# A change to a kernel

A Trainium2 kernel in raw Bass. Each change is traced through the code before it is run; then its result is given, and at the end why.

## The inputs

From the reference program:

~~~python
D_MODEL = 1024
BATCH = 1
SEQ = 256
DEPTH = 2
HEAD_DIM = 64
RET_HEADS = 4
RET_DK = 64
RET_DV = 128
DIL_HEADS = 4
SB_HEADS = 4
MIX_WIDTH = RET_HEADS * RET_DV + DIL_HEADS * HEAD_DIM + SB_HEADS * HEAD_DIM
IN_SIZES = (RET_HEADS * RET_DK, RET_HEADS * RET_DK, RET_HEADS * RET_DV, RET_HEADS * RET_DV,
            DIL_HEADS * HEAD_DIM, DIL_HEADS * HEAD_DIM, DIL_HEADS * HEAD_DIM,
            SB_HEADS * HEAD_DIM, SB_HEADS * HEAD_DIM, SB_HEADS * HEAD_DIM)
IN_WIDTH = sum(IN_SIZES)
D_FF = 2816
BLOCK = 128
RET_CHUNK = 128
WINDOWS = (128, 512, 2048)
DILATIONS = (1, 4, 16)
ROPE_THETA = 10000.0
ALPHA = (2.0 * DEPTH) ** 0.25
BETA = (8.0 * DEPTH) ** -0.25
LN_EPS = 1e-5
GN_EPS = 1e-6
FFN_RES = 0.5
N_MOD = 9
GRID_W = 64
CTX_LEN = 256
N_Q_HEADS = 8
N_KV_HEADS = 2
ATTN_WIDTH = N_Q_HEADS * HEAD_DIM
KV_WIDTH = N_KV_HEADS * HEAD_DIM
Q_BLOCK = 128
POOL_WINDOWS = (2, 4, 8, 16)
N_POOL_GROUPS = 4
POOL_GROUP_DIM = 128
CONV_WIDTH = D_MODEL
CONV_K = 3
def setup_inputs(seed=0):
    out = dict(first_inputs(seed))
    for name, value in second_inputs(seed + 1).items():
        if name != "x":
            out[name + "_2"] = value
    return out
def setup_inputs(seed=0):
    import zlib
    import numpy as np
    out = dict(_drawn_inputs(seed))
    spreads = {}
    factors = {'b_ada': 5.326,
     'ctx_2': 8.0,
     'c_ctx_2': 5.193,
     'b_mod_2': 8.0,
     'q_norm_g_2': 8.0,
     'k_norm_g_2': 8.0,
     'pool_scale_2': 8.0}
    for name, (base, spread) in spreads.items():
        noise = np.random.default_rng([zlib.crc32(name.encode()), seed]).standard_normal(out[name].shape)
        drawn = base * np.exp(spread * noise) if base else spread * noise
        out[name] = __import__('jax').numpy.asarray(drawn.astype(out[name].dtype))
    for name, factor in factors.items():
        out[name] = (out[name] * factor).astype(out[name].dtype)
    return out
~~~

## The kernel

This version passes the check below. Parts that the changes do not touch are left out, as marked.

~~~python
from contextlib import ExitStack
import numpy as np
import concourse.bass as bass
from concourse import mybir
F32 = mybir.dt.float32
R32 = mybir.dt.float32r
ALU = mybir.AluOpType
ACT = mybir.ActivationFunctionType
AX_X = mybir.AxisListType.X
P = 128
S = 256
TT = S // P
D = 1024
KC = D // P
FF = 2816
TILES = FF // P
# ... lines 17 to 46 left out
UT_TURNS = [0, 1, 3, 4, 5, 7, 9, 10, 11, 12]
ATT = [(DIL, 0), (STB, 0), (DIL, 1), (STB, 1), (RET, 0), (RET, 1)]
class Steps:
    def __init__(self, sem, names):
        self.s, self.names, self.next = sem, list(names), 0
    def at(self, name, inst=0):
        return inst * len(self.names) + self.names.index(name) + 1
# ... lines 54 to 104 left out
def build(nc, A, out):
    with ExitStack() as ctx:
        def sb(name, shape):
            return ctx.enter_context(nc.sbuf_tensor(name, shape, F32))
        def sem(name):
            return ctx.enter_context(nc.semaphore(name))
# ... lines 111 to 116 left out
        with nc.sbuf_tensor("below_parts", [P, 8, 2048], F32):
            with nc.sbuf_tensor("parts", [P, 17408], R32) as parts:
# ... lines 119 to 124 left out
        uT = sb("uT", [P, KC, S])
# ... lines 126 to 155 left out
        psum = ctx.enter_context(nc.psum_tensor("psum", [P, 8, 512], F32))
# ... lines 157 to 168 left out
        gu_hi = part(parts, 0, 2, 2, KC, P)
        gu_lo = part(parts, 4096, 2, 2, KC, P)
        d_hi = part(parts, 8192, 2, D)
        d_lo = part(parts, 10240, 2, D)
        u_hi = part(parts, 12288, KC, S)
        u_lo = part(parts, 14336, KC, S)
# ... lines 175 to 201 left out
        route = part(wm1, 1024, 4, S)
        w_router = part(mod_acc, 0, LAYERS, KC * EXPERTS)
        conv_w = part(mod_acc, 256, KC, 3)
        top8 = mod_acc[:, 300:308]
        conv_s = carve(0, 2, S + 2)
        conv_b = carve(600, 2, S)
        conv_c = carve(1200, 2, S)
        conv_z = carve(1800, 2, S)
        conv_yT = carve(3000, KC, S)
        xeT = carve(0, KC, EXPERTS * CAP)
        xe_now = carve(4096, KC, CAP)
        e_silu = carve(4352, S)
        e_h = carve(4608, S)
        e_hT = carve(4864, 2, P)
        R = carve(5120, D)
        G_now = carve(6144, TT, P)
        GT = carve(6400, S)
        sel = carve(6656, TT, EXPERTS * CAP)
        s_const = sem("constants_loaded")
        s_cvec = sem("conditions_loaded")
        pe_cols = sem("first_columns_in_psum")
        s_const2 = sem("constants2_loaded")
        s_x = sem("x_loaded")
        landed = [sem(f"landed{s}") for s in range(SLOTS)]
        first_landed = [sem(f"first_mod_landed{c}") for c in range(8)]
        mod_landed = [sem(f"mod_landed{s}") for s in range(2)]
        mod_freed = [sem(f"mod_freed{s}") for s in range(2)]
        bias_landed = sem("mod_bias_landed")
        odd_bias = sem("odd_mixer_bias_landed")
        zeroed = sem("zeroed")
        cond_sig = sem("cond_sigmoid")
        pe_mod = sem("mod_acc_summed")
        cond_made = sem("conditions")
        cond_set = sem("cond_now_set")
        mod_taken = sem("mod_taken")
        mod_stored = sem("mod_stored")
        hi_gu = sem("gate_up_high")
        hi_d = sem("down_high")
# ... lines 240 to 245 stand in the diff
        pe_down = sem("pe_down")
        cols_landed = sem("shift_scale_landed")
        cols_ready = sem("scale_plus_one")
        rows_landed = sem("gate_landed")
        gain_landed = sem("ln_gain_landed")
        lnb_landed = sem("ln_bias_landed")
        lnb_late = sem("last_ln_bias_landed")
        x_gained = sem("x_times_gain")
        x_biased = sem("x_plus_bias")
        acc_t0 = sem("first_token_tile_summed")
        pn_var = sem("norm_variance")
        pn_sqrt = sem("norm_sqrt")
        tr_first = sem("uT_first_tile")
        pn_x = sem("x_tok_tiles")
        s_ctx = sem("ctx_loaded")
        ctx_cols = sem("ctx_shift_scale_landed")
        qm_clean = sem("qm_zeroed_again")
        tr_pe = sem("turned_banks")
        tr_act = sem("uT_half_act")
        tr_dve = sem("uT_half_dve")
        s_out = sem("out_stored")
        m_pe = steps("mixer_pe", "p30 p31 p40 p41 p50 qk2 p51 qk3 p00 qk4 qk5 A0 p01 A1 B0 p10 C0 A2 B1 p11 C1 A3 B2 p20 C2 "
                     "qk0 qk1 B3 A4 C3 A5 C4 C5 p21 out".split())
        m_act = steps("mixer_act", "ev30 ev31 ev40 ev41 ev50 qk2 ev51 ev00 qk4 exp0 ev01 ln1 PT0 ev10 exp2 a1 ev11 PT2 ln3 "
                      "ev20 qk0 a3 gn_sqrt ev21 silu_g".split())
        m_dve = steps("mixer_dve", "rot1 qk3 qk5 max0 p0 na1 rot0 lk1 max2 s1 y0 am1 p2 y1 na3 lk3 y2 qk1 s3 r4 am3 r5 y3 "
                      "gn_var y".split())
        m2_pe = steps("mix2_pe", "c0 c1 p00 p01 p10 p11 p02 p12 kT q pool0 pool1 S0 S1 grp0 grp1 T0 S2".split()
                      + sum([([f"T{n + 1}"] if n < 15 else []) + [f"V{n}"] + ([f"S{n + 3}"] if n < 13 else [])
                             for n in range(16)], [])
                      + ["yT0", "yT1", "out"])
        m2_act = steps("mix2_act", "c0 c1 p00 p01 p10 p11 rms p02 p12 kT q e0 e1 grp0 grp1 PT0".split()
                       + sum([([f"e{n + 1}"] if n < 15 else []) + [f"PT{n}"] for n in range(1, 16)], []) + ["yT0"])
        m2_dve = steps("mix2_dve", ["sq", "rope", "q", "pool0", "pool1"] + [f"max{n}" for n in range(16)]
                       + ["y", "yT1"])
        cv_pe = steps("conv_pe", [f"f{fb}" for fb in range(KC)] + ["out"])
        cv_act = steps("conv_act", [f"f{fb}" for fb in range(KC)])
        cv_dve = steps("conv_dve", [f"f{fb}" for fb in range(KC)])
# ... lines 284 to 294 left out
        before = {}
# ... lines 296 to 306 left out
        def _(sp):
# ... lines 308 to 337 left out
            def step_weights(l, k, parity, j, used, between=lambda: None):
                names = ("ffn1_w_gate", "ffn1_w_up", "ffn1_w_down") if k == 0 else ("ffn2_w_gate", "ffn2_w_up", "ffn2_w_down")
                b = 3 * ((parity + k) % 2)
                sp.wait_ge(lo_gu, used)
# ... lines 342 to 345 left out
                between()
# ... lines 347 to 392 left out
            for g in (2, 0, 1, 3, 4):
                s = MIXIN_S[g]
                if g == 1:
                    sp.wait_ge(lo_gu, 1 + FFN_TILES)
# ... lines 397 to 431 left out
            for u in range(12):
                sp.wait_ge(e_pe.s, e_pe.at(slot_use(u), EXPERTS - 1))
                c0 = D * (u % 3) + 256 * (u // 3)
                sp.dma_start(part(W[:, u, :], 0, KC, 256), A["w_conv_in"][:, c0:c0 + 256]
# ... lines 436 to 522 left out
        def _(pe):
            ident = K["ident"]
            def mod_quarter(job, done, c, bank=6, first=None):
# ... lines 526 to 531 left out
                else:
                    pe.wait_ge(first_landed[4 * job + c], 16)
                w = W_mod[:, c % 2, :] if first is None else first_mod[4 * job + c]
                for kk in range(2):
                    for q in range(4):
                        ins = pe.matmul(psum[32 * q:32 * q + 32, bank, 0:256], cond_now[:, 2 * c + kk, :],
                                        part(w, 0, 2, D)[:, kk, 256 * q:256 * q + 256],
                                        start=(c == 0 and kk == 0), stop=(c == 3 and kk == 1), skip_group_check=True)
                ins.then_inc(mod_freed[c % 2], 1)
            def mod_sum(job, bank=6, acc=mod_acc):
                pe.wait_ge(mod_freed[1], job * 2 + 2)
                pe.wait_ge(mod_taken, job)
                for q in range(4):
                    ins = pe.matmul(psum[32 * q:32 * q + 32, bank, 0:256], K["ones"][:, 0:32], acc[:, 256 * q:256 * q + 256],
                                    start=True, stop=True, skip_group_check=True)
                ins.then_inc(pe_mod, 1)
            def turn(src, ready):
                for b in range(4):
                    for q in range(2):
                        for t in range(TT):
                            if b == 0 and q == 0:
                                pe.wait_ge(*ready(t))
                            c = P * (2 * b + q)
                            ins = pe.transpose(psum[:, 4 + b, S * q + P * t:S * q + P * t + P], src[:, t, c:c + P], ident[:, :])
                    ins.then_inc(tr_pe, 1)
            def turn_tile(ready, t):
                pe.wait_ge(pn_x, ready)
                for kc in range(KC):
                    c = P * (kc % 4)
                    ins = pe.transpose(psum[:, 4 + 2 * t + kc // 4, c:c + P], x_tok[:, t, P * kc:P * kc + P], ident[:, :])
                    if kc % 4 == 3:
                        ins.then_inc(tr_pe, 1)
            def turn_tiles(first):
                for t in range(TT):
                    turn_tile(first + t, t)
            def turned(inst):
                if inst in UT_TURNS:
                    pe.wait_ge(tr_first, 1 + UT_TURNS.index(inst))
                pe.wait_ge(tr_act, inst + 2)
# ... lines 571 to 584 stand in the diff
                                                stop=(n == 2 and kc == KC - 1))
                    ins.then_inc(pe_gu, 1)
                def down(t, i=0):
                    pe.wait_ge(lo_d, f0 + i * 4 + (t + 1))
                    pe.wait_ge(dve_h, f0 + i * 4 + (t + 1))
                    for tt in range(TT):
                        for n, (h_, w) in enumerate(((h_hi, d_hi), (h_hi, d_lo), (h_lo, d_hi))):
                            for h in range(2):
                                ins = pe.matmul(psum[:, 2 * tt + h, :], h_[:, t % 2, P * tt:P * tt + P],
                                                w[:, t % 2, 512 * h:512 * h + 512], start=(t == 0 and n == 0),
                                                stop=(t == TILES - 1 and n == 2), skip_group_check=True)
# ... lines 596 to 603 stand in the diff
                        gate_up(t + 1, i)
                        if t == 3:
                            mod_sum(l * JOBS_LAYER + i + (FIRST_JOBS + 2 * PAIRS * k))
                        down(t, i)
                down(TILES - 1)
                pe.wait_ge(mod_taken, l * JOBS_LAYER + (FIRST_JOBS + PAIRS + 2 * PAIRS * k))
            def times_rows(src, slots, between=lambda: None):
                at = []
                for tt in range(TT):
                    for kc in range(KC):
                        if tt == 0 and kc % 2 == 0:
                            at.append(slots(kc // 2))
                        w = part(W[:, at[kc // 2], :], 0, 2, D)
                        for h in range(2):
                            ins = pe.matmul(psum[:, 2 * tt + h, :], src[:, kc, P * tt:P * tt + P],
                                            w[:, kc % 2, 512 * h:512 * h + 512], start=(kc == 0), stop=(kc == KC - 1),
                                            skip_group_check=True)
                    if tt == 0:
                        ins.then_inc(acc_t0, 1)
                        between()
                return ins
            def mixer(l):
                def slot(u):
                    s = MIX_S[u]
                    n = STEPS // 2 + 2 if s < 3 else MIX_S[:u + 1].count(s)
                    pe.wait_ge(landed[s], (l * LAYER_FILLS[s] + n) * 16)
                    return s
                def project(g, t, bank):
                    for kc in range(KC):
                        u = 2 * MIX_GROUPS.index(g) + kc // 4
                        s = slot(u) if kc % 4 == 0 else MIX_S[u]
                        ins = pe.matmul(psum[:, bank, :], uT[:, kc, P * t:P * t + P],
                                        part(W[:, s, :], 0, 4, 512)[:, kc % 4, :], start=(kc == 0), stop=(kc == KC - 1))
                    ins.then_inc(m_pe.sig(f"p{g}{t}"), 1)
                def row_sum(n):
                    mod_sum(l * JOBS_LAYER + (FIRST_JOBS + PAIRS + n), MIX_BANK[n], mix_acc[n])
                def heads_turned(g, bank):
                    kind, hb = g // 2, g % 2
                    for n, col in enumerate((QCOL[kind], KCOL[kind])):
# ... lines 643 to 658 left out
                def second(b):
# ... lines 660 to 666 left out
                    else:
                        pe.wait_ge(m_dve.s, m_dve.at(f"lk{b}", l))
                        for hh in range(2):
                            lk = stb_z[:, hh, :]
                            pe.matmul(bk[:, hh, 0:3 * P], K["later"][:, :], lk, start=True, stop=False, skip_group_check=True)
                            ins = pe.matmul(bk[:, hh, P:S], K["ones"][:, :], lk[:, S:3 * P], start=False, stop=True,
                                            skip_group_check=True)
# ... lines 674 to 726 left out
                pe.wait_ge(m_act.s, m_act.at("ev01", l))
                project(1, 1, 1)
                pe.wait_ge(mod_taken, l * JOBS_LAYER + (FIRST_JOBS + 2 * PAIRS - 2))
                values(1)
                scores(3)
                second(2)
                pe.wait_ge(m_act.s, m_act.at("ev10", l))
                project(2, 0, 0)
                pe.wait_ge(m_dve.s, m_dve.at("y0", l))
                values(2)
                pe.wait_ge(m_dve.s, m_dve.at("rot0", l))
                heads_turned(0, 4)
                heads_turned(1, 5)
                pe.wait_ge(m_act.s, m_act.at("ev11", l))
                row_sum(3)
                second(3)
                pe.wait_ge(m_act.s, m_act.at("qk0", l))
                pe.wait_ge(m_dve.s, m_dve.at("qk1", l))
                scores(4)
                pe.wait_ge(m_dve.s, m_dve.at("y1", l))
                values(3)
                scores(5)
                pe.wait_ge(m_act.s, m_act.at("ev20", l))
                pe.wait_ge(mod_taken, l * JOBS_LAYER + (FIRST_JOBS + 2 * PAIRS - 1))
                values(4)
                values(5)
                project(2, 1, 4)
                turn(y_tok, lambda t: (m_dve.s, m_dve.at("y", l)))
                turned(l * 4 + 2)
                times_rows(uT, lambda u: slot(MIX_IN_USES + u), lambda: row_sum(4)).then_inc(m_pe.sig("out"), 1)
            for job in range(FIRST_JOBS):
                for c in range(4):
                    mod_quarter(job, job, c, bank=job, first=job)
            pe.wait_ge(s_const, 16 * len(CONSTS))
            for job in range(FIRST_JOBS):
                pe.wait_ge(mod_taken, job + 1)
                for h in range(2):
                    ins = pe.matmul(psum[:, 2, 8 * job + h:8 * job + 8:2], first_row[job][:, P * h:P * h + P], ident[:, 0:97:32],
# ... lines 765 to 778 stand in the diff
            def in_slot(phase, s):
                pe.wait_ge(landed[s], slot_landed(phase, s))
                return s
            for t in range(TT):
                turn_tile(13 + t, t)
                s = in_slot("in", MIXIN_S[2]) if t == 0 else MIXIN_S[2]
                if t == 0:
                    pe.wait_ge(pn_var, 11)
                for kc in range(KC):
                    ins = pe.matmul(psum[:, t, 0:256], ctx_uT[:, kc, P * t:P * t + P], part(W[:, s, :], 0, KC, 256)[:, kc, :],
                                    start=(kc == 0), stop=(kc == KC - 1))
                ins.then_inc(m2_pe.sig(f"c{t}"), 1)
            turned(9)
            for t, b in ((0, 0), (0, 1), (1, 0), (1, 1), (0, 2), (1, 2)):
                if t == 0 and b < 2:
                    pe.wait_ge(m2_act.s, m2_act.at(f"c{b}"))
                for n, g in enumerate(((0, 1), (2,), (3, 4))[b]):
                    s = in_slot("in", MIXIN_S[g]) if t == 0 else MIXIN_S[g]
                    for kc in range(KC):
                        ins = pe.matmul(psum[:, 3 * t + b, 256 * n:256 * n + 256], uT[:, kc, P * t:P * t + P],
                                        part(W[:, s, :], 0, KC, 256)[:, kc, :], start=(kc == 0), stop=(kc == KC - 1))
                ins.then_inc(m2_pe.sig(f"p{t}{b}"), 1)
            pe.wait_ge(m2_act.s, m2_act.at("p12"))
            pe.wait_ge(m2_dve.s, m2_dve.at("rope"))
            for n, src in enumerate((ctx_kv[:, 0, 0:P], ctx_kv[:, 1, 0:P], proj2[:, 0, 512:640], proj2[:, 1, 512:640])):
                ins = pe.transpose(psum[:, 4, P * n:P * n + P], src, ident[:, :])
            ins.then_inc(m2_pe.sig("kT"), 1)
            for j in range(4):
                for t in range(TT):
                    c = S * (j % 2) + P * t
                    ins = pe.transpose(psum[:, 5 + j // 2, c:c + P], proj2[:, t, P * j:P * j + P], ident[:, :])
            ins.then_inc(m2_pe.sig("q"), 1)
            pe.wait_ge(s_const2, 16 * len(CONSTS2))
            for i in range(2):
                for g in (2 * i, 2 * i + 1):
                    for t in range(TT):
                        ins = pe.matmul(psum[:, 2 + i, S * (g % 2):S * (g % 2) + S], proj2[:, t, 768 + P * g:768 + P * g + P],
                                        pool_c[:, g, t, :], start=(t == 0), stop=(t == TT - 1))
                ins.then_inc(m2_pe.sig(f"pool{i}"), 1)
# ... lines 818 to 860 left out
            times_rows(uT, lambda u: in_slot("out", MIXOUT_S[u])).then_inc(m2_pe.sig("out"), 1)
            def experts(layer):
                for t in range(TT):
                    for kc in range(KC):
                        ins = pe.matmul(psum[:, 4, EXPERTS * t:EXPERTS * t + EXPERTS], uT[:, kc, P * t:P * t + P],
# ... lines 866 to 884 left out
                def expert(e, first):
                    E = e + EXPERTS * layer
                    pe.wait_ge(e_dve.s, e_dve.at("xG", E))
                    for kc in range(KC):
                        pe.wait_ge(landed[kc], e * 32 + slot_landed(f"moe{layer}", kc))
                        w = part(W[:, kc, :], 0, 2, 4, 256)
                        for q in range(4):
                            ins = pe.matmul(psum[32 * q:32 * q + 32, 4, :].rearrange("p (g n) -> p g n", g=2),
                                            xe_now[:, kc, :], w[:, :, q, :], start=(kc == 0), stop=(kc == KC - 1),
                                            skip_group_check=True)
# ... lines 895 to 911 left out
                    for c in range(KC):
# ... lines 913 to 915 left out
                        for q in range(4):
                            ins = pe.matmul(psum[32 * q:32 * q + 32, 6, 0:256], e_hT[:, c % 2, 32 * (c // 2):32 * (c // 2) + 32],
                                            part(W[:, s, :], 0, 2, D)[:, c % 2, 256 * q:256 * q + 256],
                                            start=(c == 0), stop=(c == KC - 1), skip_group_check=True)
# ... lines 920 to 926 left out
                    for tt in range(TT):
                        for h in range(2):
                            ins = pe.matmul(psum[:, 2 * tt + h, :], GT[:, P * tt:P * tt + P], R[:, 512 * h:512 * h + 512],
                                            start=first, stop=True, skip_group_check=True)
# ... lines 931 to 934 left out
            turn_tiles(15)
            turned(10)
            experts(0)
            turn_tiles(17)
            turned(11)
            for fb in range(KC):
                if fb >= 2:
                    pe.wait_ge(cv_dve.s, cv_dve.at(f"f{fb - 2}"))
                for n in range(3):
                    s = 3 * (fb // 2) + n
                    if fb % 2 == 0:
                        in_slot("cin", s)
                    o = psum[:, 4 + 2 * (fb % 2) + n // 2, S * (n % 2):S * (n % 2) + S]
                    for kc in range(KC):
                        ins = pe.matmul(o, part(W[:, s, :], 0, KC, 256)[:, kc, P * (fb % 2):P * (fb % 2) + P], uT[:, kc, :],
                                        start=(kc == 0), stop=(kc == KC - 1))
                ins.then_inc(cv_pe.sig(f"f{fb}"), 1)
            pe.wait_ge(cv_dve.s, cv_dve.at("f7"))
            times_rows(conv_yT, lambda u: in_slot("cout", u)).then_inc(cv_pe.sig("out"), 1)
            turn_tiles(19)
            turned(12)
            experts(1)
        @block.scalar
        def _(act):
            copy = ACT.Identity
            def mod_row(job, row=mod_out):
                act.wait_ge(mod_taken, job + 1)
                act.dma_start(mod_rows[ds(job, 1), :].rearrange("a (h n) -> (a h) n", h=4), row[0:97:32, :]
                              ).then_inc(mod_stored, 16)
            def turn(inst):
                for b in range(2):
                    act.wait_ge(tr_pe, inst * 4 + (b + 1))
                    for q in range(2):
                        ins = act.activation(uT[:, 2 * b + q, :], psum[:, 4 + b, S * q:S * q + S], copy)
                ins.then_inc(tr_act, 1)
            def turn_tiles(inst, s, split=False):
                act.wait_ge(tr_pe, inst * 4 + 3)
                for kc in range(KC // 2):
                    src = psum[:, 6, P * kc:P * kc + P]
# ... lines 974 to 996 stand in the diff
                fill0 = l * LAYER_FILLS[3 * q] + (0, (PAIRS + 2, PAIRS)[q])[k]
                return 3 * q, (fill0 + i + (t // 4 + 1)) * 16
            def high_gate_up(l, k, t, i=0):
                f0 = 1 + l * (2 * TILES) + k * TILES
                b, n = weights(l, k, t, i)
                if t % 2 == 0:
                    act.wait_ge(landed[b], n)
                    act.wait_ge(landed[b + 1], n)
                act.wait_ge(pe_gu, f0 + i * 4 + (t - 1) if t else max(f0 - 1, 1))
                for g in range(2):
                    ins = act.activation(gu_hi[:, t % 2, g, :, :],
                                         part(W[:, b + g, :], 0, KC, STEP)[:, :, P * (t % 2):P * (t % 2) + P], copy)
                ins.then_inc(hi_gu, 1)
            def ffn(l, k, then=None):
                f0 = 1 + l * (2 * TILES) + k * TILES
                def high_down(t, i=0):
                    b, n = weights(l, k, t, i)
                    if t % 2 == 0:
                        act.wait_ge(landed[b + 2], n)
                    act.wait_ge(pe_down, f0 + i * 4 + (t - 1) if t else f0)
                    act.activation(d_hi[:, t % 2, :], part(W[:, b + 2, :], 0, 2, D)[:, t % 2, :], copy
                                   ).then_inc(hi_d, 1)
                def silu(t, i=0):
                    act.wait_ge(pe_gu, f0 + i * 4 + (t + 1))
                    if t >= 1:
                        act.wait_ge(dve_h, f0 + i * 4 + (t - 1))
                    act.activation(silu_g[:, t % 2, :], psum[:, 4 + t % 2, 0:S], ACT.Silu).then_inc(act_silu, 1)
                high_down(0)
                silu(0)
                with act.Fori(0, PAIRS) as i:
                    for t in range(1, 5):
                        high_gate_up(l, k, t + 1, i)
                        high_down(t, i)
                        silu(t, i)
                        if t == 4:
                            mod_row(l * JOBS_LAYER + i + (FIRST_JOBS + 2 * PAIRS * k))
                high_down(TILES - 1)
                if then is not None:
# ... lines 1035 to 1038 left out
            def mixer(l):
                def evacuate(g, t, bank):
                    act.wait_ge(m_pe.s, m_pe.at(f"p{g}{t}", l))
                    act.activation(proj[:, t, 512 * g:512 * g + 512], psum[:, bank, :], copy).then_inc(m_act.sig(f"ev{g}{t}"), 1)
                def row_out(n):
                    mod_row(l * JOBS_LAYER + (FIRST_JOBS + PAIRS + n))
                def heads(g, bank):
# ... lines 1046 to 1048 left out
                    for hh in range(2):
                        rows_ = slice(64 * hh, 64 * hh + 64)
                        act.activation(qm[rows_, NH * kind + 2 * hb + hh, :], bk[rows_, 0:S], copy)
                    act.activation(kT[:, 2 * kind + hb, :], bk[:, S:2 * S], copy).then_inc(m_act.sig(f"qk{g}"), 1)
# ... lines 1053 to 1064 left out
                def p_turned(b):
                    act.wait_ge(m_pe.s, m_pe.at(f"B{b}", l))
                    act.activation(dil_pT, psum[:, 4 + 2 * (b % 2):6 + 2 * (b % 2), 0:3 * P], copy
# ... lines 1068 to 1070 left out
                    act.activation(att[b % 2], att[b % 2], ACT.Exp).then_inc(m_act.sig(f"a{b}"), 1)
                evacuate(3, 0, 4)
                evacuate(3, 1, 5)
                evacuate(4, 0, 6)
                evacuate(4, 1, 7)
                evacuate(5, 0, 4)
                heads(2, 6)
                row_out(0)
                evacuate(5, 1, 5)
                row_out(1)
                evacuate(0, 0, 0)
                heads(4, 6)
                row_out(2)
                exps(0)
                evacuate(0, 1, 1)
                logs(1)
                p_turned(0)
                evacuate(1, 0, 0)
                exps(2)
                stick(1)
                evacuate(1, 1, 1)
                p_turned(2)
                logs(3)
                act.wait_ge(m_pe.s, m_pe.at("C2", l))
                evacuate(2, 0, 0)
                heads(0, 4)
                stick(3)
                row_out(3)
                act.wait_ge(m_dve.s, m_dve.at("gn_var", l))
                act.activation(rstd[:, :], rstd[:, :], ACT.Sqrt).then_inc(m_act.sig("gn_sqrt"), 1)
                evacuate(2, 1, 4)
                act.drain()
                act.activation(proj[:, :, RG:RG + 512], proj[:, :, RG:RG + 512], ACT.Silu).then_inc(m_act.sig("silu_g"), 1)
                turn(l * 4 + 2)
            act.wait_ge(s_cvec, 16)
            act.activation(cvec[:, 1, :, :], cvec[:, 0, :, :], ACT.Sigmoid).then_inc(cond_sig, 1)
            for job in range(FIRST_JOBS):
                mod_row(job, first_row[job])
            act.wait_ge(s_const, 16 * len(CONSTS))
# ... lines 1110 to 1116 stand in the diff
                else:
                    norm_turn(3, 4, split=True)
                ffn(l, 0)
                norm_turn(3 * l + 1, 4 * l + 1)
                mixer(l)
                for t in range(2):
                    high_gate_up(l, 1, t)
                norm_turn(3 * l + 2, 4 * l + 3, split=True)
                mod_row(l * JOBS_LAYER + (FIRST_JOBS + 2 * PAIRS - 1))
                ffn(l, 1, (1, 0) if l == 0 else None)
            act.wait_ge(ctx_cols, 32)
            act.activation(ctx_mod[:, 1, :], ctx_mod[:, 1, :], copy, bias=K["ones"][:, 0:1])
            act.drain()
            for b in range(4):
                if b == 2:
                    root(5, 0)
                act.wait_ge(tr_pe, 4 * 8 + b + 1)
                for q in range(2):
                    kc = 2 * b + q
                    ins = act.activation(ctx_uT[:, kc, :], psum[:, 4 + b, S * q:S * q + S], copy, bias=ctx_mod[:, 0, kc:kc + 1],
                                         scale=ctx_mod[:, 1, kc:kc + 1])
            ins.then_inc(tr_act, 1)
            turn_first(9, 6)
            root(5, 1)
            turn_tiles(9, 6)
            for t in range(TT):
                act.wait_ge(m2_pe.s, m2_pe.at(f"c{t}"))
                act.activation(ctx_kv[:, t, :], psum[:, t, 0:256], copy).then_inc(m2_act.sig(f"c{t}"), 1)
            def columns_out(t, b):
                c, w = ((0, 512), (512, 256), (768, 512))[b]
                act.wait_ge(m2_pe.s, m2_pe.at(f"p{t}{b}"))
                act.activation(proj2[:, t, c:c + w], psum[:, 3 * t + b, 0:w], copy).then_inc(m2_act.sig(f"p{t}{b}"), 1)
            for t in range(TT):
                for b in range(2):
                    columns_out(t, b)
            act.wait_ge(m2_dve.s, m2_dve.at("sq"))
            act.activation(stats[:, 0:4, :], stats[:, 0:4, :], ACT.Sqrt).then_inc(m2_act.sig("rms"), 1)
            for t in range(TT):
                columns_out(t, 2)
            act.wait_ge(m2_pe.s, m2_pe.at("kT"))
            act.activation(kT2[:, :], psum[:, 4, :], copy).then_inc(m2_act.sig("kT"), 1)
            act.wait_ge(m2_pe.s, m2_pe.at("q"))
            act.wait_ge(qm_clean, 1)
            for j in (2, 3):
                for g in range(2):
                    rows_ = slice(64 * g, 64 * g + 64)
                    ins = act.activation(qm[rows_, 2 * j + g, :], psum[rows_, 6, S * (j % 2):S * (j % 2) + S], copy)
# ... lines 1164 to 1169 left out
            for n in range(16):
                if n < 15:
                    exp2(n + 1)
                if n == 0:
                    for i in range(2):
                        act.wait_ge(m2_pe.s, m2_pe.at(f"grp{i}"))
                        for g in (2 * i, 2 * i + 1):
                            ins = act.activation(uT[:, 4 + g, :], psum[:, 2 + i, S * (g % 2):S * (g % 2) + S], copy, scale=p_scale[:, g:g + 1])
                        ins.then_inc(m2_act.sig(f"grp{i}"), 1)
                act.wait_ge(m2_pe.s, m2_pe.at(f"T{n}"))
                act.activation(probT[:, n % 2, :], psum[:, 6 + n % 2, :], copy).then_inc(m2_act.sig(f"PT{n}"), 1)
            act.wait_ge(m2_pe.s, m2_pe.at("yT0"))
            act.activation(uT[:, 0:2, :], part(psum[:, 4, :], 0, 2, S), copy).then_inc(m2_act.sig("yT0"), 1)
            def experts(layer):
# ... lines 1184 to 1188 left out
                for kc in (0, 2, 4, 6):
                    act.wait_ge(r_pe.s, r_pe.at(f"g{kc}", layer))
                    act.activation(xeT[:, kc, 0:P], psum[:, kc, 0:P], copy, bias=u_shift[:, kc:kc + 1], scale=u_scale[:, kc:kc + 1]
                                   ).then_inc(r_act.sig(f"g{kc}"), 1)
                def expert(e, first):
# ... lines 1194 to 1196 left out
                    if first:
                        for kc in (0, 2, 4, 6):
                            act.wait_ge(r_pe.s, r_pe.at(f"s{kc}", layer))
                            act.activation(xeT[:, kc, P:4 * P], psum[:, kc % 4, 0:3 * P], copy, bias=u_shift[:, kc:kc + 1],
                                           scale=u_scale[:, kc:kc + 1]).then_inc(r_act.sig(f"s{kc}"), 1)
                    act.wait_ge(e_pe.s, e_pe.at("hT", E))
                    act.activation(e_hT[:, :, :], part(psum[:, 5, :], 0, 4, P)[:, 0:2, :], copy).then_inc(e_act.sig("hT"), 1)
                    act.wait_ge(e_pe.s, e_pe.at("d3", E))
                    for q in range(2):
                        ins = act.activation(R[32 * q:32 * q + 32, 256 * q:256 * q + 256], psum[32 * q:32 * q + 32, 6, 0:256], copy)
# ... lines 1207 to 1213 left out
            for fb in range(KC):
# ... lines 1215 to 1218 left out
                act.activation(conv_c[:, fb % 2, :], bk[:, S:2 * S], copy)
                act.activation(conv_b[:, fb % 2, :], bk[:, 0:S], copy).then_inc(cv_act.sig(f"f{fb}"), 1)
            norm_turn(9, 12)
            experts(1)
            for t in range(TT):
                root(9, t)
        @block.vector
        def _(dve):
# ... lines 1227 to 1237 left out
                        dve.wait_ge(pe_mod, done + 1)
                        ins = dve.tensor_scalar(acc[:, :], w, col, None, mul)
                    else:
                        ins = dve.scalar_tensor_tensor(acc[:, :], w, col, acc[:, :], mul, add)
                    if kk:
                        ins.then_inc(mod_freed[c % 2], 1)
            def mod_row(job, ready, bank=6, row=None, bias=mod_bias, odd=0):
                dve.wait_ge(*ready)
                if bias is mod_bias:
                    dve.wait_ge(bias_landed, job * 16 + (16 - 16 * odd))
                else:
                    dve.wait_ge(odd_bias, 16 * odd)
                if row is None:
                    dve.wait_ge(mod_stored, job * 16)
                    row = mod_out
                dve.tensor_tensor(row[:, :], psum[:, bank, 0:256], bias[:, :], add).then_inc(mod_taken, 1)
            def columns(s, evacuated=None):
                dve.wait_ge(*((cols_landed, s * 64) if s else (pe_cols, 1)))
                if evacuated is not None:
                    dve.wait_ge(*evacuated)
                if s:
                    dve.scalar_tensor_tensor(u_scale[:, :], scale_c[:, :], 1.0, gain_c[:, :], add, mul)
                    dve.scalar_tensor_tensor(u_shift[:, :], scale_c[:, :], 1.0, bias_c[:, :], add, mul)
                    dve.drain()
                    dve.tensor_tensor(u_shift[:, :], u_shift[:, :], shift_c[:, :], add).then_inc(cols_ready, 1)
                else:
                    dve.tensor_copy(u_shift[:, :], psum[:, 2, 0:KC])
                    dve.tensor_scalar(u_scale[:, :], psum[:, 2, KC:2 * KC], 1.0, None, add).then_inc(cols_ready, 1)
                dve.drain()
            def turn(inst):
                for b in (2, 3):
                    dve.wait_ge(tr_pe, inst * 4 + (b + 1))
                    for q in range(2):
                        ins = dve.tensor_copy(uT[:, 2 * b + q, :], psum[:, 4 + b, S * q:S * q + S])
                ins.then_inc(tr_dve, 1)
            def turn_tiles(inst, split=False):
                dve.wait_ge(tr_pe, inst * 4 + 4)
                for kc in range(KC // 2, KC):
# ... lines 1276 to 1286 stand in the diff
                            dve.wait_ge(tr_act, inst + 2)
                        ks = slice(4 * h, 4 * h + 4)
                        ins = dve.tensor_tensor(u_lo[:, ks, :], uT[:, ks, :], u_hi[:, ks, :].bitcast(F32), sub)
                    ins.then_inc(u_low, 1)
            def times_gain(s):
                dve.wait_ge(gain_landed, s * 16)
                for t in range(TT):
                    ins = dve.tensor_tensor(x_tok[:, t, :], x_tok[:, t, :], gain_row[:, :], mul)
                ins.then_inc(x_gained, 1)
            def plus_bias(s):
                dve.wait_ge(lnb_landed, s * 16)
                for t in range(TT):
                    ins = dve.tensor_tensor(x_tok[:, t, :], x_tok[:, t, :], gain_row[:, :], add)
                ins.then_inc(x_biased, 1)
            def norm(s, summed, alpha, res, eps, last=False):
                dve.wait_ge(rows_landed, s * 16 + 16)
                if res is not None:
                    dve.tensor_scalar(gate_row[:, :], gate_row[:, :], 1.0, res, add, mul)
                    dve.drain()
                if last:
                    dve.wait_ge(gain_landed, 160)
                    dve.wait_ge(lnb_late, 16)
                def gated(t):
                    dve.wait_ge(*summed[t])
                    dve.tensor_tensor(part(tmp[:, t, :], 0, 2, 512), psum[:, 2 * t:2 * t + 2, :], part(gate_row[:, :], 0, 2, 512), mul)
                def moments(t):
                    dve.drain()
                    dve.scalar_tensor_tensor(tmp[:, t, :], x_tok[:, t, :], alpha, tmp[:, t, :], mul, add)
                    dve.drain()
                    for h in range(2):
                        dve.bn_stats(stats[:, 2 * t + h, :], tmp[:, t, 512 * h:512 * h + 512])
                    dve.drain()
                    dve.bn_aggr(mv[:, t, :], stats[:, 2 * t:2 * t + 2, :])
                    dve.drain()
                    dve.tensor_scalar(inv[:, t:t + 1], mv[:, t, 1:2], eps, None, add).then_inc(pn_var, 1)
                def scaled(t):
                    dve.wait_ge(pn_sqrt, 2 * s + t + 1)
                    dve.reciprocal(inv[:, t:t + 1], rstd[:, t:t + 1])
                    if last:
# ... lines 1326 to 1338 left out
            def low_gate_up(l, k, t, i=0):
                f0 = 1 + l * (2 * TILES) + k * TILES
                b = 3 * ((t // 2 + k) % 2)
                dve.wait_ge(hi_gu, f0 + i * 4 + (t + 1))
                dve.wait_ge(pe_gu, f0 + i * 4 + (t - 1) if t else max(f0 - 1, 1))
                for g in range(2):
                    ins = dve.tensor_tensor(gu_lo[:, t % 2, g, :, :],
                                            part(W[:, b + g, :], 0, KC, STEP)[:, :, P * (t % 2):P * (t % 2) + P],
                                            gu_hi[:, t % 2, g, :, :].bitcast(F32), sub)
                ins.then_inc(lo_gu, 1)
            def ffn(l, k, then=None):
                f0 = 1 + l * (2 * TILES) + k * TILES
                s = 3 * l + 2 * k
                def low_down(t, i=0):
                    b = 3 * ((t // 2 + k) % 2)
                    dve.wait_ge(hi_d, f0 + i * 4 + (t + 1))
                    dve.wait_ge(pe_down, f0 + i * 4 + (t - 1) if t else f0)
                    dve.tensor_tensor(d_lo[:, t % 2, :], part(W[:, b + 2, :], 0, 2, D)[:, t % 2, :],
                                      d_hi[:, t % 2, :].bitcast(F32), sub).then_inc(lo_d, 1)
                def hidden(t, i=0):
                    dve.wait_ge(act_silu, f0 + i * 4 + (t + 1))
                    if t >= 1:
                        dve.wait_ge(pe_down, f0 + i * 4 + (t - 1))
# ... lines 1362 to 1408 left out
            def mixer(l):
# ... lines 1410 to 1542 left out
                turn(l * 4 + 2)
                mixer_blocks(4)
            for sem_ in (hi_gu, hi_d, lo_gu, lo_d, pe_gu, pe_down, act_silu, dve_h, tr_act, tr_dve, pe_mod):
# ... lines 1546 to 1559 left out
            for l in range(LAYERS):
                s = 3 * l
                turn_tiles(4 * l, split=True)
# ... lines 1563 to 1568 left out
                turn_tiles(4 * l + 1)
# ... lines 1570 to 1577 left out
                turn_tiles(4 * l + 3, split=True)
# ... lines 1579 to 1583 left out
            turn_tiles(9)
# ... lines 1585 to 1643 left out
            dve.tensor_copy(uT[:, 2:4, :], part(psum[:, 5, :], 0, 2, S)).then_inc(m2_dve.sig("yT1"), 1)
# ... lines 1645 to 1714 left out
            turn_tiles(10)
# ... lines 1716 to 1718 left out
            turn_tiles(11)
# ... lines 1720 to 1736 left out
            turn_tiles(12)
# ... lines 1738 to 1775 left out
~~~

## The check

Each version is built for the chip and then run in the instruction-level simulator with its race detector on. The run must end, and the outputs must be finite and agree with the reference within bounds. A version can fail by a data race, a semaphore race, a deadlock, NaN or inf, wrong values, a read of memory that it has not written, or a refusal by the build. The simulator fills memory that was never written with NaN and refuses most reads of bytes that still belong to an earlier tile. The race detector takes semaphore waits and drains, with what follows from them, as order. Queue order serves between TensorE's matmuls and transposes, except in the row-tile case below; on another engine it does not order a compute instruction's write after an earlier compute instruction's read, whatever the distance. It also counts as data races, when nothing orders them, two engines on one PSUM bank and 32-partition quadrant, reads included; two matmuls from different row tiles of one tiling mode into one bank and quadrant; and two Pool instructions in which different Q7 cores both read or both write the same 16 partitions, the cores being counted from each operand's start partition. A wait on an engine's compute instruction covers its earlier compute instructions. Most reads of SBUF or PSUM bytes last written under another tensor's name are refused, padding included.

## Change 1, to the kernel above

~~~diff
--- before.py
+++ after.py
@@ -240,6 +240,7 @@
         lo_gu = sem("gate_up_low")
         lo_d = sem("down_low")
         u_low = sem("uT_low")
+        u_first = sem("uT_high_first_tile")
         pe_gu = sem("pe_gate_up")
         act_silu = sem("act_silu")
         dve_h = sem("dve_hidden")
@@ -571,14 +572,31 @@
                 pe.wait_ge(tr_dve, inst + 2)
             def ffn(l, k):
                 f0 = 1 + l * (2 * TILES) + k * TILES
+                def products(t, g, n, c0, c1):
+                    w, u = ((gu_hi, u_hi), (gu_lo, u_hi), (gu_hi, u_lo))[n]
+                    for kc in range(KC):
+                        ins = pe.matmul(psum[:, 4 + t, S * g + c0:S * g + c1], w[:, t, g, kc, :], u[:, kc, c0:c1],
+                                        start=(g == n == kc == c0 == 0), stop=(g == 1 and n == 2 and kc == KC - 1), skip_group_check=True)
+                    return ins
+                def first_tokens(t):
+                    pe.wait_ge(lo_gu, f0 + (t + 1))
+                    for g in range(2):
+                        for n in range(2):
+                            products(t, g, n, 0, P)
+                def other_tokens(t):
+                    for g in range(2):
+                        for n in range(2):
+                            products(t, g, n, P, S)
+                    pe.wait_ge(u_low, l * 2 + (k + 1))
+                    for g in range(2):
+                        ins = products(t, g, 2, 0, S)
+                    ins.then_inc(pe_gu, 1)
                 def gate_up(t, i=0):
                     pe.wait_ge(lo_gu, f0 + i * 4 + (t + 1))
                     if t >= 2:
                         pe.wait_ge(dve_h, f0 + i * 4 + (t - 1))
                     for g in range(2):
                         for n, (w, u) in enumerate(((gu_hi, u_hi), (gu_lo, u_hi), (gu_hi, u_lo))):
-                            if t == 0 and g == 0 and n == 2:
-                                pe.wait_ge(u_low, l * 2 + (k + 1))
                             for kc in range(KC):
                                 ins = pe.matmul(psum[:, 4 + t % 2, S * g:S * g + S], w[:, t % 2, g, kc, :],
                                                 u[:, kc, :], start=(n == 0 and kc == 0),
@@ -596,8 +614,18 @@
                         if t == TILES - 1 and tt == 0:
                             ins.then_inc(acc_t0, 1)
                     ins.then_inc(pe_down, 1)
-                gate_up(0)
-                gate_up(1)
+                turn = 6 * l + 4 * k + 1
+                turn_tile(turn, 0)
+                if turn == 1:
+                    turn_tile(turn + 1, 1)
+                pe.wait_ge(u_first, 2 * l + k + 1)
+                first_tokens(0)
+                if turn > 1:
+                    turn_tile(turn + 1, 1)
+                first_tokens(1)
+                turned(4 * l + 3 * k)
+                other_tokens(0)
+                other_tokens(1)
                 down(0)
                 with pe.Fori(0, PAIRS) as i:
                     for t in range(1, 5):
@@ -765,14 +793,10 @@
                                     start=True, stop=True)
             ins.then_inc(pe_cols, 1)
             for l in range(LAYERS):
-                turn_tiles(6 * l + 1)
-                turned(l * 4)
                 ffn(l, 0)
                 turn_tiles(6 * l + 3)
                 turned(l * 4 + 1)
                 mixer(l)
-                turn_tiles(6 * l + 5)
-                turned(l * 4 + 3)
                 ffn(l, 1)
             turn(ctx_tok, lambda t: (s_ctx, 16))
             pe.wait_ge(tr_act, 10)
@@ -974,23 +998,31 @@
                     ins = act.activation(uT[:, kc, P:S], src, copy, bias=u_shift[:, kc:kc + 1], scale=u_scale[:, kc:kc + 1])
                 if split:
                     act.drain()
-                    ins = act.activation(u_hi[:, 0:4, :], uT[:, 0:4, :], copy)
+                    ins = act.activation(u_hi[:, 0:4, P:S], uT[:, 0:4, P:S], copy)
                 ins.then_inc(tr_act, 1)
-            def turn_first(inst, s):
+            def turn_first(inst, s, split=False, between=lambda: None):
                 act.wait_ge(cols_ready, s + 1)
                 for kc in range(KC):
                     if kc % 4 == 0:
                         act.wait_ge(tr_pe, inst * 4 + kc // 4 + 1)
                     src = psum[:, 4 + kc // 4, P * (kc % 4):P * (kc % 4) + P]
                     ins = act.activation(uT[:, kc, 0:P], src, copy, bias=u_shift[:, kc:kc + 1], scale=u_scale[:, kc:kc + 1])
+                    if kc == 5:
+                        between()
                 ins.then_inc(tr_first, 1)
+                if split:
+                    act.drain()
+                    act.activation(u_hi[:, :, 0:P], uT[:, :, 0:P], copy).then_inc(u_first, 1)
             def root(s, t):
                 act.wait_ge(pn_var, 2 * s + t + 1)
                 act.activation(rstd[:, t:t + 1], inv[:, t:t + 1], ACT.Sqrt).then_inc(pn_sqrt, 1)
             def norm_turn(s, inst, split=False):
                 root(s - 1, 0)
-                turn_first(inst, s)
-                root(s - 1, 1)
+                if split:
+                    turn_first(inst, s, True, lambda: root(s - 1, 1))
+                else:
+                    turn_first(inst, s)
+                    root(s - 1, 1)
                 turn_tiles(inst, s, split)
             def weights(l, k, t, i=0):
                 q = (t // 2 + k) % 2
@@ -1110,7 +1142,7 @@
             act.wait_ge(zeroed, 3)
             for l in range(LAYERS):
                 if l == 0:
-                    turn_first(0, 0)
+                    turn_first(0, 0, True)
                     turn_tiles(0, 0, split=True)
                     for t in range(2):
                         high_gate_up(0, 0, t)
@@ -1276,11 +1308,11 @@
                     src = psum[:, 7, P * (kc % 4):P * (kc % 4) + P]
                     ins = dve.tensor_scalar(uT[:, kc, P:S], src, u_scale[:, kc:kc + 1], u_shift[:, kc:kc + 1], mul, add)
                 if split:
-                    dve.wait_ge(tr_first, 1 + UT_TURNS.index(inst))
-                    dve.drain()
-                    ins = dve.tensor_copy(u_hi[:, 4:8, :], uT[:, 4:8, :])
+                    dve.drain()
+                    ins = dve.tensor_copy(u_hi[:, 4:8, P:S], uT[:, 4:8, P:S])
                 ins.then_inc(tr_dve, 1)
                 if split:
+                    dve.wait_ge(u_first, 1 + [0, 3, 4, 7].index(inst))
                     dve.drain()
                     for h in (1, 0):
                         if h == 0:
~~~

### Trace

1. Hunks in order.
- Semaphores: `u_first` is added.
- PE `ffn`: `products`, `first_tokens` and `other_tokens` build tiles 0 and 1 in banks 4 and 5, one token half at a time. The `u_low` wait leaves `gate_up`.
- PE call sites: `turn_tiles(6l+1)`, `turn_tiles(6l+5)` and their `turned` calls move inside `ffn`, with `turn = 6l+4k+1`.
- ACT: `turn_tiles` now copies `u_hi[:,0:4,P:S]`. `turn_first` gains a split copy of `u_hi[:,:,0:P]`, which increments `u_first`, and a `between` hook. `norm_turn` puts `root(s-1,1)` into that hook, and layer 0 calls `turn_first(0, 0, True)`.
- DVE: it copies `u_hi[:,4:8,P:S]` only. The `tr_first` wait is replaced by a `u_first` wait placed after `tr_dve`.

2. Counts. `turn` is 1, 5, 7, 11 for (l,k) = (0,0), (0,1), (1,0), (1,1), equal to the removed 6l+1 and 6l+5. `turned(4*l+3*k)` gives 0, 3, 4, 7, the old instances. `u_first` is incremented by ACT alone, at instances 0, 3, 4, 7. PE waits for `2*l+k+1` = 1, 2, 3, 4; DVE waits for `1+[0,3,4,7].index(inst)` = 1, 2, 3, 4. There is one incrementer and the waits are monotonic, so each wait has one meaning. `tr_pe` still gets two increments per tile in the same order. The local name `turn` in PE `ffn` hides the function only inside `ffn`, which never calls it; `turn_tile` and `turned` are separate functions.

3. Accumulation bits. Is the second token half, which has no start flag, added to stale data? In bank 4, `start=(g == n == kc == c0 == 0)` is true only for the first matmul of `first_tokens(0)`, with output columns 0:128. The Trainium skill's PSUM page says that such a matmul clears the bits of the whole 2 KiB bank on the quadrants written, here all four. Columns 256:384 (g=1) therefore overwrite at n=0, kc=0. Columns 128:256 and 384:512 have clear bits until `other_tokens(0)` overwrites them at n=0, kc=0. Between the two calls PE writes bank 5 and, for `turn` > 1, banks 6 and 7 (tile 1 transposes), never bank 4. Bank 5 has its own start in `first_tokens(1)`. The n=2 products add over 0:S of each g, where every bit is set. Each column gets 3×8 products once.

4. Can matmuls into banks 4 and 5 meet readers? `turn_tile(turn,0)` puts tile 0 there, kc 0..3 in bank 4 and kc 4..7 in bank 5. ACT reads all eight in `turn_first`, then drains, then copies and increments `u_first`. `pe.wait_ge(u_first, ...)` precedes `first_tokens(0)`, so both banks are free. ACT reads bank 6 and DVE bank 7 for tile 1; the new matmuls write only 5 and 4. `down(0)` on banks 0..3 follows `turned` and `pn_x` for both tiles, which follow DVE's gated reads of banks 0..3.

5. Does `first_tokens` read unwritten operands? It reads `u_hi[:,kc,0:P]` for all eight kc, which ACT now writes entirely with `u_hi[:, :, 0:P]`. `gu_hi` and `gu_lo` slot t are guarded by `lo_gu >= f0+t+1`, and DVE raised that after `hi_gu`. `other_tokens` reads P:S: kc 0..3 from ACT under `tr_act`, kc 4..7 from DVE under `tr_dve`, both in `turned`. The n=2 product reads `u_lo` after `u_low`.

6. DVE `u_lo`. For h=1 it reads `uT[:,4:8,:]` and `u_hi[:,4:8,:]`. The 0:P half is ACT's, covered by `u_first` (the increment is on the u_hi copy, so the earlier uT writes are covered). The P:S half is DVE's own, followed by `dve.drain()`. For h=0 `tr_act` at `inst+2` adds the ACT half P:S. The removed `tr_first` wait served a read of 0:P that the narrowed copy no longer makes. The first drain still lies between the uT P:S writes and the copy.

7. Overwriting `u_hi` earlier. ACT now writes kc 4..7 in 0:P after tile 0's transposes instead of leaving them to DVE. The previous readers of `u_hi` under its own name are the last FFN's matmuls and DVE's `u_lo` subtraction. The matmuls precede the transposes on PE, whose matmuls complete in program order; the subtraction reached PE through `u_low`. ACT's `tr_pe` wait covers both. DVE work on the second token tile may still run at this time, in `tmp`, `inv` and `x_tok`. The allocation of `tmp` is in left-out lines, so an overlay with `parts` cannot be excluded.

8. Deadlock. For turn 1, ACT issues `high_gate_up(0,0,t)` only after `turn_tiles`, which needs tile 1's transposes. PE has `if turn == 1: turn_tile(turn + 1, 1)` before its `lo_gu` wait, and that breaks the cycle. For turns 5 and 11 ACT runs `high_gate_up(l,1,t)` before `norm_turn`. For turn 7 it is passed `(1, 0)` as `then`, whose body is left out. The remaining question is DVE: for turn > 1 PE blocks in `first_tokens(0)` on `lo_gu` before transposing tile 1. If DVE issued `low_gate_up` after its `turn_tiles`, which waits `tr_pe, inst*4+4`, both would stop. DVE `ffn` has the same `then` parameter, but the calls around the mixer are left out. The old PE code waited `lo_gu` before `u_low`, which fits either placement. This stays the one printed dependency that could close a cycle.

9. The moved root. `root(s-1,1)` now runs after kc=5 of `turn_first`. It needs `pn_var` for tile 1, made by DVE `moments(1)`, whose inputs are the finished FFN or mixer sums. The earlier ACT order already had `cols_ready` and both `tr_pe` waits ahead of this root. It now comes two evacuations earlier, and `u_first` comes after it; `moments(1)` itself contains no wait on `u_first` or `lo_gu`. DVE `scaled(1)` then gets `pn_sqrt`, PE gets `pn_x`, and tile 1 follows. The inc on `tr_first` still goes to the kc=7 activation, since `between` runs at kc=5 and the loop sets `ins` again at kc=6 and kc=7.

10. Later FFN steps. `pe_gu` gets one increment at the end of each `other_tokens(t)`, after the last read of `gu_hi`/`gu_lo` slot t. `high_gate_up(2)` waits `pe_gu >= f0+1`, which means tile 0 is complete. `silu(0)` waits the same value before reading bank 4, while PE is on bank 5. Middle trips t=2..5 use the unchanged `gate_up` with `dve_h`; `u_low` was already awaited. The last trip and `down(TILES-1)` are unaltered.

11. Legality. The new matmuls use K=128, M=128, N=128 with the same operand tensors as before. The new copies are SBUF to SBUF on ACT and DVE, over 4 or 8 runs of 128 elements.

12. Weighing. No printed line yields a race, a wrong value or an unwritten read. The riskiest new access is `first_tokens` reading `u_hi` 0:P and overwriting banks 4 and 5, closed by `pe.wait_ge(u_first, 2 * l + k + 1)`. The residual risk is a deadlock from the unseen place of DVE's `low_gate_up`, with a smaller one from an unseen overlay. The forecast is a pass.

Verdict before the run: it passes the check (chance of passing: 81 in 100).

### Result

The version passed the check. It also gave the right result on a Trainium2 chip.

## Why change 1 passed

A near version deadlocked:

~~~text
DeadlockException: Deadlock detected!
simulate(): machine quiescent with 48 timeline(s) still parked — deadlock:
  core 0 I-1160: parked on SemWait { wait: SyncWait { sync_type: semaphore, id: 140, ant_name: Some("gate_up_low"), wait_mode: sem_ge_imm, wait_value: Some(2), wait_reg: None }, receive_overhead_ns: 29 }
  core 0 I-1177: parked on Devi
~~~

From that version to this one:

~~~diff
--- before.py
+++ after.py
@@ -577,5 +577,5 @@
                     for kc in range(KC):
                         ins = pe.matmul(psum[:, 4 + t, S * g + c0:S * g + c1], w[:, t, g, kc, :], u[:, kc, c0:c1],
-                                        start=(n == 0 and kc == 0), stop=(n == 2 and kc == KC - 1), skip_group_check=True)
+                                        start=(g == n == kc == c0 == 0), stop=(g == 1 and n == 2 and kc == KC - 1), skip_group_check=True)
                     return ins
                 def first_tokens(t):
@@ -617,7 +617,10 @@
                 turn = 6 * l + 4 * k + 1
                 turn_tile(turn, 0)
+                if turn == 1:
+                    turn_tile(turn + 1, 1)
                 pe.wait_ge(u_first, 2 * l + k + 1)
                 first_tokens(0)
-                turn_tile(turn + 1, 1)
+                if turn > 1:
+                    turn_tile(turn + 1, 1)
                 first_tokens(1)
                 turned(4 * l + 3 * k)
~~~

The place most easily broken is the first FFN, `turn` = 1. ACT there runs `turn_first(0, 0, True)`, then `turn_tiles(0, 0, split=True)`, whose first line waits for `tr_pe` 3, and only then `high_gate_up(0, 0, t)`. `low_gate_up` waits for `hi_gu` 2 before it can raise `lo_gu` to 2. PE's `first_tokens(0)` waits for that 2, since `f0` = 1.

The kept line is `if turn == 1:` with `turn_tile(turn + 1, 1)` ahead of `first_tokens(0)`. It brings `tr_pe` to 4, so ACT and DVE can both proceed.

The near version transposed tile 1 after `first_tokens(0)`. `tr_pe` stayed at 2, ACT never reached `high_gate_up`, and I-1160 parked on `gate_up_low` with `wait_value: Some(2)`. That value matches this first wait; taking I-1160 as PE's wait is likely, since the message names no engine. The rule comes from the code: a producer's wait must not depend on work placed behind the consumer's wait.

For `turn` > 1 the later place is kept. At 5 and 11 ACT issues `high_gate_up(l, 1, t)` before `norm_turn`; the lines deciding 7, and DVE's placement, are left out.

The other changed line, the single start per bank, concerns values. By the Trainium skill's PSUM page a start clears a whole bank's bits, so the older flags would likely lose sums. The deadlock hid this; not run alone.

The trace in hindsight. The forecast was right. Step 8 decided it: it found the cycle at `turn` 1 and the line that breaks it, as the near version's run confirms. Step 3 correctly closed the accumulation bits: one start per bank, 24 products per column.

Step 11 is false in one point. Step 11 says "The new matmuls use K=128, M=128, N=128"; `products(t, g, 2, 0, S)` has N=256, which still fits a bank, so its conclusion stands.

Step 7 left a `tmp` overlay open, and step 8 left DVE's `low_gate_up` placement and the `then` body open, all on left-out lines. The pass settles that no deadlock and no detected race arises from them in the simulator; the chip run gave the right result.

To carry over. When a wait is moved ahead of transposes, follow each call site separately, the first one especially: check that the awaited producer does not itself first wait for those transposes. When a bank's sums are split into column parts that lie on the same quadrants and are open at once, check that only the first matmul into the bank on those quadrants carries the start flag.
